# A change to a kernel

A Trainium2 kernel in raw Bass. Each change is traced through the code before it is run; then its result is given, and at the end why.

## The inputs

From the reference program:

~~~python
D_MODEL = 1024
BATCH = 1
SEQ = 1024
DEPTH = 1
N_MIXERS = 3
RMS_EPS = 1e-6
BLOCK = 128
NEG = -1e30
SWA_HEAD_DIM = 64
SWA_HEADS = D_MODEL // SWA_HEAD_DIM
SWA_KV_HEADS = SWA_HEADS // 8
SWA_GROUP = SWA_HEADS // SWA_KV_HEADS
WINDOW = 128
SB_HEAD_DIM = 64
SB_HEADS = D_MODEL // SB_HEAD_DIM
RET_QK_DIM = 256
RET_HEADS = D_MODEL // RET_QK_DIM
RET_V_DIM = 2 * RET_QK_DIM
D_FF = 4 * D_MODEL
N_A = len(range(0, DEPTH, N_MIXERS))
N_B = len(range(1, DEPTH, N_MIXERS))
N_C = len(range(2, DEPTH, N_MIXERS))
DEPTH_2 = 2
GRID_W = 64
CTX_LEN = 256
EPS = 1e-6
A_WIDTH = D_MODEL // 2
A_CONV_W = 31
B_GROUPS = 4
B_WIDTH = D_MODEL // 2
B_GROUP_DIM = B_WIDTH // B_GROUPS
C_WIDTH = D_MODEL // 2
C_CONV_W = 3
HEAD_DIM = 64
N_Q_HEADS = (D_MODEL // 2) // HEAD_DIM
N_KV_HEADS = max(N_Q_HEADS // 4, 1)
Q_GROUP = N_Q_HEADS // N_KV_HEADS
ATT_WIDTH = N_Q_HEADS * HEAD_DIM
KV_WIDTH = N_KV_HEADS * HEAD_DIM
ROPE_BASE = 10000.0
NEG_INF = -1e30
EVEN_MIX = A_WIDTH + B_WIDTH
def setup_inputs(seed=0):
    out = dict(first_inputs(seed))
    for name, value in second_inputs(seed + 1).items():
        if name != "x":
            out[name + "_2"] = value
    return out
def setup_inputs(seed=0):
    import zlib
    import numpy as np
    out = dict(_drawn_inputs(seed))
    spreads = {}
    factors = {'attn_norm': 5.591,
     'mlp_norm': 3.002,
     'final_norm': 2.846,
     'swa_sinks': 10.853,
     'ctx_2': 45.437,
     'c_ctx_2': 2.942,
     'e_norm_2': 8.0,
     'e_b_mod_2': 5.342,
     'e_a_conv_b_2': 8.0,
     'e_a_ln_g_2': 8.0,
     'e_a_ln_b_2': 8.0,
     'e_a_pw_b_2': 8.0,
     'o_norm_2': 7.615,
     'o_b_mod_2': 3.609,
     'o_sink_2': 8.0,
     'final_norm_2': 24.672}
    for name, (base, spread) in spreads.items():
        noise = np.random.default_rng([zlib.crc32(name.encode()), seed]).standard_normal(out[name].shape)
        drawn = base * np.exp(spread * noise) if base else spread * noise
        out[name] = __import__('jax').numpy.asarray(drawn.astype(out[name].dtype))
    for name, factor in factors.items():
        out[name] = (out[name] * factor).astype(out[name].dtype)
    return out
~~~

## The kernel

This version passes the check below. Parts that the changes do not touch are left out, as marked.

~~~python
from contextlib import ExitStack
import concourse.bass as bass
from concourse import mybir
ALU = mybir.AluOpType
ACT = mybir.ActivationFunctionType
F32 = mybir.dt.float32
F32R = mybir.dt.float32r
BF16 = mybir.dt.bfloat16
P = 128
D = 1024
KC = D // P
SEQ = 1024
CTX = 256
TOK = SEQ + CTX
TN = 512
NB = SEQ // P
# ... lines 17 to 20 left out
CONV_OUT = SEQ + PAD + CTX
EPS = 1e-6
STAGES = [("qkv", 10), ("wo", 8), ("mlp", 64), ("ein", 20), ("dft", 6), ("fw", 1), ("pw", 2),
# ... lines 24 to 29 left out
UNITS = _n
PARAMS = [("attn_norm", 8), ("mlp_norm", 8), ("final_norm", 8), ("e_norm", 8), ("o_norm", 8),
          ("final_norm2", 8), ("b_mod", 48), ("conv_w", HALF * TAPS), ("conv_b", 4), ("ln_g", 4),
          ("ln_b", 4), ("pw_b", 4), ("c_conv_w", 12), ("sinks", 16), ("o_sink", 8)]
PC = {}
_n = 0
for _name, _count in PARAMS:
    PC[_name] = _n
    _n += _count
NPAR = _n
# ... lines 40 to 47 left out
def build(nc, t):
# ... lines 49 to 55 left out
    def sem(name):
        return es.enter_context(nc.semaphore(name))
    with es:
        banks = es.enter_context(nc.psum_tensor("banks", [P, 8, TN], F32))
        def bank(b, n=TN):
            return banks[:, b, 0:n]
        at = A_FIX
        par = sb("par", [NPAR], at); at += 4 * NPAR + 32 - (4 * NPAR) % 32
# ... lines 64 to 71 left out
        stat = sb("stat", [5, 3, 8], at); at += 480
# ... lines 73 to 88 left out
        def split_unit(pool, base, i, s):
# ... lines 90 to 92 left out
            pool.tensor_tensor(wH[:, slot, :], wst[:, slot, :], ones[:, 0:1].to_broadcast([P, KC * P]), ALU.mult)\
# ... lines 94 to 97 left out
        def stream(eng, one, lo, hi):
            if (hi - lo) // 2 > 1:
                with eng.Fori(0, (hi - lo) // 2) as i:
                    one(eng, lo, i, 0)
                    one(eng, lo, i, 1)
            elif hi - lo >= 2:
                one(eng, lo, 0, 0)
                one(eng, lo, 0, 1)
            if (hi - lo) % 2:
                one(eng, hi - 1, 0, 0)
        def loads(sp, first, last):
            lo = W0[first] + 3 if W0[first] else 0
            hi = min(W0[last] + dict(STAGES)[last] + 3, UNITS)
            stream(sp, load_unit, lo, hi)
        def splits(pool, first, last):
            lo = W0[first] + 1 if W0[first] else 0
            hi = min(W0[last] + dict(STAGES)[last] + 1, UNITS)
            stream(pool, split_unit, lo, hi)
# ... lines 116 to 146 left out
        class Norm:
            def __init__(self, name, x, tiles, gain, shift, outs, tmp, out32=None, chunks=KC, bank0=0, x_ready=None):
                self.x, self.x_ready, self.tiles, self.chunks, self.bank0 = x, x_ready, tiles, chunks, bank0
                self.gain, self.shift, self.outs, self.out32 = gain, shift, outs, out32
                self.sq = sb(name + "_sq", [4, TN], tmp)
                self.rs = sb(name + "_rs", [len(tiles), TN], tmp + 8 * KB)
                self.v = sb(name + "_v", [3, TN], tmp + 14 * KB)
# ... lines 154 to 161 left out
            def act(self, act):
                C = self.chunks
                for ti, (c0, n) in enumerate(self.tiles):
# ... lines 165 to 172 left out
                    act.activation(self.rs[:, ti, 0:n], bank(self.bank0 + ti, n), ACT.Sqrt, bias=eps[:, 0:1],
                                   scale=1.0 / (C * P)).then_inc(norm_sems["rms_ready"], 1)
                if self.outs is None:
                    return
                for j in range(len(self.tiles) * C):
# ... lines 178 to 180 left out
                    act.activation(self.outs(0, c, ti), self.v[:, j % 3, 0:n], ACT.Identity,
                                   bias=self.shift(c, ti) if self.shift else 0.0).then_inc(norm_sems["hi_ready"], 1)
# ... lines 183 to 188 left out
            def dve(self, dve):
                C = self.chunks
                total = len(self.tiles) * C
                def low(j):
# ... lines 193 to 195 left out
                    H, L = self.outs(0, c, ti).bitcast(F32), self.outs(1, c, ti)
                    if self.shift:
                        dve.scalar_tensor_tensor(L, self.v[:, j % 3, 0:n], self.shift(c, ti), H,
                                                 ALU.add, ALU.subtract).then_inc(norm_sems["ready"], 1)
                    else:
                        dve.tensor_tensor(L, self.v[:, j % 3, 0:n], H, ALU.subtract).then_inc(norm_sems["ready"], 1)
                for ti, (c0, n) in enumerate(self.tiles):
                    self.wait(dve, "rms_ready", ti + 1)
                    dve.reciprocal(self.rs[:, ti, 0:n], self.rs[:, ti, 0:n]).then_inc(norm_sems["rstd_ready"], 1)
                    self.wait(dve, "rstd_ready", ti + 1)
                    for c in range(C):
                        j = ti * C + c
                        if self.outs is None:
                            dve.scalar_tensor_tensor(self.out32(c, ti), self.x(c, ti), self.gain(c, ti),
                                                     self.rs[:, ti, 0:n], ALU.mult, ALU.mult).then_inc(norm_sems["ready"], 1)
# ... lines 211 to 213 left out
                        dve.scalar_tensor_tensor(self.v[:, j % 3, 0:n], self.x(c, ti), self.gain(c, ti),
                                                 self.rs[:, ti, 0:n], ALU.mult, ALU.mult).then_inc(norm_sems["v_ready"], 1)
# ... lines 216 to 219 left out
        def cols(tensor):
# ... lines 221 to 223 left out
        def pcol(name, c):
            return par[:, PC[name] + c:PC[name] + c + 1]
# ... lines 226 to 240 left out
        with nc.Block() as block:
            @block.sync
            def _(sp):
                for c in range(KC):
                    sp.dma_start(h[:, c, :], t["x"][:, c, :]).then_inc(x_loaded, 16)
                sp.dma_start(par[:], t["par"]).then_inc(par_loaded, 16)
# ... lines 247 to 258 left out
            def _(act):
# ... lines 260 to 263 left out
                act.copy(cdsH[:], cds[:]).then_inc(cds_hi, 1)
                def hi(i, s, dst):
                    for ti in range(2):
                        j = (2 * i + s) * 2 + ti
                        act.wait_ge(qkv_done, j + 1)
                        act.copy(dst(ti), bank(s * 2 + ti)).then_inc(qkv_hi, 1)
                with act.Fori(0, 4) as i:
                    for s in range(2):
                        hi(i, s, lambda ti: aH[:, bass.ds(2 * i + s, 1), TN * ti:TN * ti + TN].rearrange("p a n -> p (a n)"))
                hi(4, 0, lambda ti: kH[:, TN * ti:TN * ti + TN])
                hi(4, 1, lambda ti: vT[:, TN * ti:TN * ti + TN])
            @block.vector
            def _(dve):
# ... lines 277 to 281 left out
                dve.tensor_scalar(sink8[:], par[:, PC["sinks"]:PC["sinks"] + 24], 8.0, None, ALU.mult)
                def lo(i, s, H, L):
# ... lines 284 to 287 left out
                            .then_inc(qkv_drained, 1)
                with dve.Fori(0, 4) as i:
                    for s in range(2):
                        lo(i, s, *[(lambda ti, a=a: a[:, bass.ds(2 * i + s, 1), TN * ti:TN * ti + TN]
                                    .rearrange("p a n -> p (a n)")) for a in (aH, aL)])
                lo(4, 0, lambda ti: kH[:, TN * ti:TN * ti + TN], lambda ti: kL[:, TN * ti:TN * ti + TN])
            @block.tensor
            def _(pe):
                pe.sem_inc(units_begun, 1)
                pe.wait_ge(consts_set, 2)
                norm1.pe(pe)
                norm1.wait(pe, "rms_ready", 2)
                linear(pe, W0["qkv"], 10, TILES1, hl(uH, uL), qkv_done, qkv_drained,
                       lambda pe, ti, k: norm1.wait(pe, "ready", ti * KC + k + 1))
        def attention(name, steps, s_tiles, t_tiles, heads, W, QH, QL, KH, KL, vzH, vzL, in1, sink_of,
                      Lat, PTat, nslots, gate=None, vsrc=None, vblocks=0, pre_sp=None, chain_max=False, waits=()):
            S_RING, T_RING, O_BANK = 4, 3, 7
            logits = sb(name + "_logits", [3, heads, W], Lat)
# ... lines 306 to 320 stand in the diff
                offs = [(e[5], e[5] + e[4]) for x in s_tiles(st) for e in x]
                return min(a for a, b in offs), max(b for a, b in offs)
            with nc.Block() as block:
                @block.sync
                def _(sp):
                    pre_sp(sp)
                    if gate:
                        for k in range(N):
                            if k >= 2:
                                sp.wait_ge(gated, k - 1)
                            sp.dma_start(gate["tile"](k % 2), gate["source"](steps[k][0])).then_inc(gate["loaded"][k % 2], 16)
                @block.tensor
                def _(pe):
                    for b in range(vblocks):
                        if b % 4 == 0 and b >= 8:
                            pe.wait_ge(v_lo, b // 4 - 1)
                        m = pe.transpose(banks[:, b // 4 % 2, (b % 4) * P:(b % 4 + 1) * P], vsrc[:, b * P:(b + 1) * P], ident[:])
                        if b % 4 == 3 or b == vblocks - 1:
                            m.then_inc(v_done, 1)
                    pe.wait_ge(v_lo, (vblocks + 3) // 4)
                    for sm, val in waits:
                        pe.wait_ge(sm, val)
                    def score(k, x):
                        g = sidx[k] + x
                        if g >= S_RING:
                            pe.wait_ge(s_free, g - S_RING + 1)
                        n, cg = steps[k]
                        for y, (hs, kv, c, col, w, off, boff) in enumerate(s_tiles(steps[k])[x]):
                            rows = slice(64 * kv, 64 * kv + 64)
                            q = slice(n * P, n * P + P)
                            _, m = mm3(pe, banks[:, g % S_RING, boff:boff + w], QH[rows, c, q], QL[rows, c, q],
                                       KH[rows, col:col + w], KL[rows, col:col + w], True, True)
                        m.then_inc(s_done, 1)
                    def turn(k, x):
                        g = tidx[k] + x
                        kv, vb, off = t_tiles(steps[k])[x]
# ... lines 357 to 363 stand in the diff
                        m.then_inc(t_done, 1)
                    def weigh(k, x):
                        g = tidx[k] + x
                        kv, vb, off = t_tiles(steps[k])[x]
                        last = x == len(t_tiles(steps[k])) - 1
                        if x == 0 and k >= 1:
                            pe.wait_ge(o_lo, k)
                        pe.wait_ge(p_lo, g + 1)
                        _, m = mm3(pe, bank(O_BANK), vzH[:, vb, kv, :], vzL[:, vb, kv, :], pTH[:, g % nslots, :],
# ... lines 373 to 387 stand in the diff
                        n = min(4, vblocks - 4 * b)
                        dve.wait_ge(v_hi, 2 * b + 2)
                        for kv in range(2):
                            f = slice(64 * kv, 64 * kv + 64)
                            m = dve.tensor_tensor(vzL[:, 4 * b:4 * b + n, kv, f],
                                                  banks[:, b % 2, 0:n * P].rearrange("p (b f) -> p b f", b=n)[:, :, f],
                                                  vzH[:, 4 * b:4 * b + n, kv, f].bitcast(F32), ALU.subtract)
                        m.then_inc(v_lo, 1)
                    def logit(k, x):
                        g = sidx[k] + x
                        dve.wait_ge(s_done, g + 1)
                        tiles = s_tiles(steps[k])[x]
                        if tiles[0][5] >= 384:
                            dve.wait_ge(s_free, g)
                        for y, (hs, kv, c, col, w, off, boff) in enumerate(tiles):
                            head = kv * (heads_all // 2) + c
                            if off >= 384:
                                init, acc = stat[:, MX, k % 3, hs:hs + 1], stat[:, MX2, k % 3, hs:hs + 1]
                            else:
                                init = sink8[:, sink_of(head):sink_of(head) + 1]
                                acc = stat[:, MX, k % 3, hs:hs + 1]
                            m = dve.tensor_tensor_reduce(
                                out=logits[:, k % 3, hs, off:off + w], in0=banks[:, g % S_RING, boff:boff + w],
                                in1=in1(head, off, w, steps[k]), scale=1.0, scalar=init, op0=ALU.add, op1=ALU.max,
                                accum_out=acc)
                        m.then_inc(s_free, 1)
                    heads_all = 16 if not chain_max else 8
                    def low(k, x):
                        g = tidx[k] + x
# ... lines 417 to 467 stand in the diff
                        n = min(4, vblocks - 4 * b)
                        act.wait_ge(v_done, b + 1)
                        act.wait_ge(vz_zero, 2)
                        for kv in range(2):
# ... lines 472 to 501 stand in the diff
                    pool.memset(vzL[:].bitcast(F32), 0.0).then_inc(vz_zero, 1)
# ... lines 503 to 512 stand in the diff
        bias_loaded = sem("bias_loaded")
        def s_tiles1(st):
            n, cg = st
            lo = P if n == 0 else 0
            return [[(2 * ci + kv, kv, 4 * cg + ci, (n - 1) * P + lo, 256 - lo, lo, 256 * (ci % 2) + lo)
                     for ci in (c2, c2 + 1)] for c2 in (0, 2) for kv in range(2)]
        def t_tiles1(st):
            n, cg = st
            return [(kv, n - 1 + sblk, sblk * P) for kv in range(2) for sblk in range(1 if n == 0 else 0, 2)]
        attention("swa", [(n, cg) for n in range(NB) for cg in range(2)], s_tiles1, t_tiles1, 8, 256, aH, aL, kH, kL,
                  vz1H, vz1L, lambda head, off, w, st: bias8[:, head, off:off + w], lambda head: head,
                  A_R + 48 * KB, A_R, 5, vsrc=vT, vblocks=NB,
                  pre_sp=lambda sp: sp.dma_start(bias8[:], t["bias8"]).then_inc(bias_loaded, 16),
                  waits=[(bias_loaded, 16)])
        x_again, wo_done, wo_drained = sem("x_again"), sem("wo_done"), sem("wo_drained")
        with nc.Block() as block:
            @block.sync
            def _(sp):
# ... lines 531 to 536 left out
            def _(dve):
                dve.wait_ge(x_again, 16)
                with dve.Fori(0, 4) as i:
                    for s in range(2):
                        for ti in range(2):
                            dve.wait_ge(wo_done, (2 * i + s) * 2 + ti + 1)
                            dst = h[:, bass.ds(2 * i + s, 1), TN * ti:TN * ti + TN].rearrange("p a n -> p (a n)")
                            dve.tensor_tensor(dst, bank(s * 2 + ti), dst, ALU.add).then_inc(wo_drained, 1)
# ... lines 545 to 556 left out
        (cvec_loaded, cvec_silu, up_done, up_drained, a_hi, a_sq, a_lo, down_done, down_drained, mod_sum) = (
            sem(x) for x in ("cvec_loaded cvec_silu up_done up_drained a_hi a_sq a_lo down_done down_drained "
                             "mod_sum").split())
        mod_loaded = [sem(f"mod_loaded{i}") for i in range(MODS)]
        base = W0["mlp"]
        with nc.Block() as block:
# ... lines 563 to 597 left out
            def _(dve):
# ... lines 599 to 602 left out
                with dve.Fori(0, QUARTERS) as q:
                    with dve.Fori(0, 4) as i:
                        for s in range(2):
                            for ti in range(2):
                                j = q * 16 + (2 * i + s) * 2 + ti
                                dve.wait_ge(up_drained, j + 1 + 4)
                                dve.tensor_tensor(asq[:, ti, :], relu[:, ti, :], relu[:, ti, :], ALU.mult).then_inc(a_sq, 1)
                                dve.wait_ge(a_sq, j + 1)
                                dve.wait_ge(a_hi, j + 1)
                                H, L = (a[:, bass.ds(2 * i + s, 1), TN * ti:TN * ti + TN].rearrange("p a n -> p (a n)")
                                        for a in (aH, aL))
                                dve.tensor_tensor(L, asq[:, ti, :], H.bitcast(F32), ALU.subtract).then_inc(a_lo, 1)
                        for m in range(MODS):
                            dve.wait_ge(mod_loaded[m], (q * 4 + i + 1) * 16)
                            n = 12 * q + 3 * i + m
                            for v in range(2):
                                dve.wait_ge(mod_sum, 2 * n + v + 5)
                                dve.scalar_tensor_tensor(
                                    mod_junk[:], mod_w[:, m, :], 1.0, cvec[:, v, :], ALU.mult, ALU.mult,
                                    accum_out=modv[:, bass.ds(12 * q + 3 * i + m, 1), v:v + 1].rearrange("p a n -> p (a n)"))\
                                    .then_inc(mod_sum, 1)
                    with dve.Fori(0, 4) as i:
                        for s in range(2):
                            for ti in range(2):
# ... lines 627 to 629 left out
                                dve.tensor_tensor(dst, bank(4 + s * 2 + ti), dst, ALU.add).then_inc(down_drained, 1)
# ... lines 631 to 666 left out
        def mod_norm(name, layer, tmp, bank0, x_ready):
            return Norm(name, lambda c, ti: tile_of(x, c, ti), TILES2,
                        lambda c, ti: gmod[:, layer, c, vec(ti):vec(ti) + 1],
                        lambda c, ti: modv[:, 24 * layer + c, vec(ti):vec(ti) + 1],
                        lambda part, c, ti: tile_of(u2L if part else u2H, c, ti), tmp, bank0=bank0, x_ready=x_ready)
# ... lines 672 to 680 left out
        (ctx_loaded, x_spilled, mod_ready, mod_step, ein_done, ein_drained, ci_ready, ci_zero, conv_step,
         folded, fold_step, b_hi, b_lo) = (sem(v) for v in (
             "ctx_loaded x_spilled mod_ready mod_step ein_done ein_drained ci_ready ci_zero conv_step folded "
             "fold_step b_hi b_lo").split())
# ... lines 685 to 697 left out
        with nc.Block() as block:
# ... lines 699 to 705 left out
            def _(act):
# ... lines 707 to 719 left out
                with act.Fori(0, 2) as i:
                    for s in range(2):
# ... lines 722 to 726 left out
                        act.copy(bH[:, g, 0:SEQ].rearrange("p a n -> p (a n)"), bf[:]).then_inc(b_hi, 1)
                        act.copy(bH[:, g, SEQ:TOK].rearrange("p a n -> p (a n)"), bt[:, SEQ:TOK]).then_inc(b_hi, 1)
# ... lines 729 to 740 left out
            def _(pool):
# ... lines 742 to 747 left out
                with pool.Fori(0, HALF) as i:
# ... lines 749 to 752 left out
                    pool.tensor_tensor(ci[:, MAIN0:MAIN0 + SEQ], sig[:, 0:SEQ], val[:, 0:SEQ], ALU.mult)
                    pool.tensor_tensor(ci[:, CTX0:CTX0 + CTX], sig[:, SEQ:TOK], val[:, SEQ:TOK], ALU.mult)\
                        .then_inc(ci_ready, 1)
                with pool.Fori(0, 2) as i:
                    for s in range(2):
# ... lines 758 to 762 left out
                        pool.tensor_tensor(bt[:, 0:512], bt[:, 0:512], bt[:, 512:1024], ALU.add).then_inc(fold_step, 1)
                        pool.wait_ge(fold_step, 2 * g + 2)
                        pool.tensor_tensor(bf[:, 512:768], bt[:, 0:256], bt[:, 256:512], ALU.subtract)
                        pool.tensor_tensor(bf[:, 768:1024], bt[:, 0:256], bt[:, 256:512], ALU.add).then_inc(folded, 1)
# ... lines 767 to 769 left out
                        for o, src, n in ((0, bf[:], SEQ), (SEQ, bt[:, SEQ:TOK], CTX)):
                            m = pool.tensor_tensor(bL[:, gg, o:o + n].rearrange("p a n -> p (a n)"), src,
# ... lines 772 to 775 left out
            def _(dve):
                norm3.dve(dve)
                for v in range(2):
                    dve.tensor_tensor(modv[:, :, v], modv[:, :, v], par[:, PC["b_mod"]:PC["b_mod"] + 48], ALU.add)\
                        .then_inc(mod_step, 1)
                dve.wait_ge(mod_step, 2)
                for layer, name in enumerate(("e_norm", "o_norm")):
                    for v in range(2):
                        m = dve.scalar_tensor_tensor(gmod[:, layer, :, v], modv[:, 24 * layer + 8:24 * layer + 16, v], 1.0,
                                                     par[:, PC[name]:PC[name] + 8], ALU.add, ALU.mult)
# ... lines 786 to 789 left out
                with dve.Fori(0, HALF) as c:
                    dve.wait_ge(ci_ready, c + 2)
                    for tap in range(TAPS):
                        src = conv_in[:, bass.ds(c, 1), tap:tap + CONV_OUT].rearrange("p a n -> p (a n)")
                        dst = conv_out[:, bass.ds(c, 1), :].rearrange("p a n -> p (a n)")
                        w = par[:, bass.ds(c * TAPS + (PC["conv_w"] + tap), 1)]
                        if tap == 0:
                            dve.tensor_scalar(dst, src, w, par[:, bass.ds(c + PC["conv_b"], 1)], ALU.mult, ALU.add)\
                                .then_inc(conv_step, 1)
                        else:
                            dve.wait_ge(conv_step, c * TAPS + tap)
                            dve.scalar_tensor_tensor(dst, src, w, dst, ALU.mult, ALU.add).then_inc(conv_step, 1)
# ... lines 802 to 817 left out
        (sum_done, centred, ln_sq_ready, ln_sq_used, ln_rms, ln_rstd, ln_v, ln_silu, s_hi, s_lo, z_done, z_hi,
         z_lo) = (sem("ln_" + v) for v in "sum_done centred sq_ready sq_used rms rstd v silu s_hi s_lo z_done z_hi z_lo".split())
        Z_BANKS = (6, 0)
        jobs = [(ti, c) for ti in range(3) for c in range(HALF)]
        with nc.Block() as block:
# ... lines 823 to 844 left out
            def _(act):
# ... lines 846 to 850 left out
                for z in range(2 * ZC):
                    act.wait_ge(z_done, z + 1)
                    act.copy(zH[:, z // 2, TN * (z % 2):TN * (z % 2) + TN], bank(Z_BANKS[z // 2 % 2] + z % 2)).then_inc(z_hi, 1)
# ... lines 854 to 863 left out
                for j, (ti, c) in enumerate(jobs):
# ... lines 865 to 867 left out
                    act.activation(v, v, ACT.Silu, bias=pcol("ln_b", c)).then_inc(ln_silu, 1)
                    act.wait_ge(ln_silu, j + 1)
                    act.copy(sH[:, c, c0:c0 + n], v).then_inc(s_hi, 1)
            @block.vector
            def _(dve):
                for j, (ti, c) in enumerate(jobs):
# ... lines 874 to 876 left out
                    dve.scalar_tensor_tensor(v, bank(ti, n), -1.0 / 512, v, ALU.mult, ALU.add).then_inc(centred, 1)
# ... lines 878 to 882 left out
                for ti, (c0, n) in enumerate(STILES):
                    dve.wait_ge(ln_rms, ti + 1)
                    dve.reciprocal(rs[:, ti, 0:n], rs[:, ti, 0:n]).then_inc(ln_rstd, 1)
                    dve.wait_ge(ln_rstd, ti + 1)
                    for c in range(HALF):
                        v = conv_out[:, c, c0:c0 + n]
                        dve.scalar_tensor_tensor(v, v, pcol("ln_g", c), rs[:, ti, 0:n], ALU.mult, ALU.mult).then_inc(ln_v, 1)
# ... lines 890 to 910 left out
        with nc.Block() as block:
# ... lines 912 to 980 left out
            def _(act):
                for j, (b, o, n, g, dst, scale) in enumerate(fjobs):
# ... lines 983 to 985 left out
                    act.activation(dst(fH, g), banks[:, b, o:o + n], ACT.Copy, scale=scale).then_inc(f_hi, 1)
                for j, (yc, gc, bias, ti) in enumerate(mjobs):
                    act.wait_ge(mix_v, j + 1)
                    act.copy(tile_of(yH, yc, ti), gv[:, j % 3, 0:TILES2[ti][1]]).then_inc(y_hi, 1)
            @block.vector
            def _(dve):
                for j, (b, o, n, g, dst, scale) in enumerate(fjobs):
                    dve.wait_ge(f_hi, j + 1)
                    dve.scalar_tensor_tensor(dst(fL, g), banks[:, b, o:o + n], scale, dst(fH, g).bitcast(F32), ALU.mult,
                                             ALU.subtract).then_inc(f_lo, 1)
                def low(j):
                    yc, gc, bias, ti = mjobs[j]
# ... lines 998 to 1000 left out
                for j, (yc, gc, bias, ti) in enumerate(mjobs):
# ... lines 1002 to 1007 left out
                    if bias is None:
                        dve.tensor_tensor(gv[:, j % 3, 0:n], bank(j % 6, n), g, ALU.mult).then_inc(mix_v, 1)
                    else:
                        dve.scalar_tensor_tensor(gv[:, j % 3, 0:n], bank(j % 6, n), bias, g, ALU.add, ALU.mult)\
# ... lines 1012 to 1017 left out
        with nc.Block() as block:
# ... lines 1019 to 1027 left out
            def _(dve):
                dve.wait_ge(x_back, 32)
                with dve.Fori(0, 4) as i:
                    for s in range(2):
                        for ti, (c0, n) in enumerate(TILES2):
# ... lines 1033 to 1036 left out
                            dve.scalar_tensor_tensor(dst, bank(s * T3 + ti, n), g, dst, ALU.mult, ALU.add)\
# ... lines 1038 to 1062 left out
        names = ("x2_spilled rope_loaded kv_done k_drained rt_ready rot_done rr_ready rot_v q_hi q_lo q_done kc_hi "
                 "ag_done ag_drained ag_stored cc_done cc_drained cx_done cx_drained cb_done cb_drained cg_done cg_drained "
                 "c_step c_v yc_hi yc_lo prod_zero rt_used").split()
        S = {v: sem("o_" + v) for v in names}
        norm5 = mod_norm("norm5", 1, A_M, 0, None)
        with nc.Block() as block:
# ... lines 1069 to 1084 left out
            def _(pe):
# ... lines 1086 to 1111 left out
                for v in ("cc", "cx", "cb", "cg"):
                    pe.sem_inc(S[v + "_drained"], 2)
                with pe.Fori(0, 4) as i:
                    for y, v in enumerate(("cc", "cx", "cb", "cg")):
# ... lines 1116 to 1118 left out
            def _(act):
                norm5.act(act)
                norm5.wait(act, "ready", 3 * KC)
                def rot_in(n0, ti, done, at, b):
# ... lines 1123 to 1126 left out
                    act.copy(rt[:, ti, :], bank(b)).then_inc(S["rt_ready"], 1)
                def rot_hi(n0, ti, dst):
                    act.wait_ge(S["rot_v"], n0 + ti + 1)
                    act.copy(dst, rv[:, ti, :]).then_inc(S["q_hi"], 1)
# ... lines 1131 to 1133 left out
                act.copy(k2H[:, SEQ:TOK], bank(2, CTX)).then_inc(S["kc_hi"], 1)
                for ti in range(2):
                    rot_hi(0, ti, k2H[:, TN * ti:TN * ti + TN])
                for ti, (c0, n) in enumerate(TILES2):
                    act.wait_ge(S["kv_done"], 4 + ti)
                    act.copy(v2T[:, c0:c0 + n], bank(3 + ti, n)).then_inc(S["k_drained"], 1)
# ... lines 1140 to 1157 left out
                with act.Fori(0, 4) as i:
                    for ti in range(2):
                        act.wait_ge(S["cc_done"], 2 * i + ti + 1)
                        act.wait_ge(S["cx_drained"], 2 * i + 2)
                        act.copy(cc[:, TN * ti:TN * ti + TN], bank(ti)).then_inc(S["cc_drained"], 1)
# ... lines 1163 to 1166 left out
                    for ti in range(2):
                        act.wait_ge(S["c_v"], 2 * i + ti + 3)
                        act.copy(ycH[:, bass.ds(i, 1), TN * ti:TN * ti + TN].rearrange("p a n -> p (a n)"), cw[:, ti, :])\
# ... lines 1170 to 1172 left out
            def _(dve):
# ... lines 1174 to 1177 left out
                def rot(n0, ti):
# ... lines 1179 to 1183 left out
                    dve.tensor_tensor(rr[:, ti, :], bank(6 + ti), rope[:, 1, w], ALU.mult).then_inc(S["rr_ready"], 1)
                    dve.tensor_tensor(rt[:, ti, :], rt[:, ti, :], rope[:, 0, w], ALU.mult).then_inc(S["rt_used"], 1)
                    dve.wait_ge(S["rt_used"], j + 1)
                    dve.wait_ge(S["rr_ready"], j + 3)
                    dve.tensor_tensor(rv[:, ti, :], rt[:, ti, :], rr[:, ti, :], ALU.add).then_inc(S["rot_v"], 1)
# ... lines 1189 to 1198 left out
                with dve.Fori(0, 2) as i:
                    for s in range(2):
# ... lines 1201 to 1203 left out
                        for ti in range(2):
                            H, L = (a[:, bass.ds(2 * i + s, 1), TN * ti:TN * ti + TN].rearrange("p a n -> p (a n)")
# ... lines 1206 to 1213 left out
                with dve.Fori(0, 4) as i:
                    for ti in range(2):
# ... lines 1216 to 1218 left out
                        dve.tensor_tensor(prod[:, 1 + TN * ti:1 + TN * ti + TN], bank(2 + ti), cc[:, TN * ti:TN * ti + TN],
                                          ALU.mult).then_inc(S["cx_drained"], 1)
                    dve.wait_ge(S["cx_drained"], 2 * i + 4)
                    for tap in range(3):
                        w = par[:, bass.ds(3 * i + (PC["c_conv_w"] + tap), 1)]
                        if tap == 0:
                            dve.tensor_scalar(cv[:], prod[:, 0:SEQ], w, None, ALU.mult).then_inc(S["c_step"], 1)
                        else:
                            dve.wait_ge(S["c_step"], 3 * i + tap)
                            dve.scalar_tensor_tensor(cv[:], prod[:, tap:tap + SEQ], w, cv[:], ALU.mult, ALU.add)\
                                .then_inc(S["c_step"], 1)
                    dve.wait_ge(S["c_step"], 3 * i + 3)
                    for ti in range(2):
                        c = cv[:, TN * ti:TN * ti + TN]
                        dve.wait_ge(S["cb_done"], 2 * i + ti + 1)
                        dve.tensor_tensor(c, bank(4 + ti), c, ALU.mult).then_inc(S["cb_drained"], 1)
                    for ti in range(2):
                        dve.wait_ge(S["cb_drained"], 2 * i + ti + 3)
                        dve.wait_ge(S["cg_drained"], 2 * i + ti + 3)
                        dve.tensor_tensor(cw[:, ti, :], cv[:, TN * ti:TN * ti + TN], cs[:, ti, :], ALU.mult).then_inc(S["c_v"], 1)
                    for ti in range(2):
                        H, L = (a[:, bass.ds(i, 1), TN * ti:TN * ti + TN].rearrange("p a n -> p (a n)") for a in (ycH, ycL))
# ... lines 1241 to 1244 left out
        vz2L = sb("vz2L", [10, 2, P], A_M + 10 * KB, F32R)
        gate_tile = sb("gate_tile", [2, HALF, P], A_M + 25 * KB)
        gated_out = sb("gated_out", [HALF, P], A_X + 37 * KB)
        ag_loaded = [sem("ag_loaded0"), sem("ag_loaded1")]
        def span(n):
            return max(n - 1, 0), min(n + 2, NB)
        def s_tiles2(st):
            n, _ = st
            lo, hi = span(n)
            w = (hi - lo) * P
            out = []
            for c2 in (0, 2):
                for ci in (c2, c2 + 1):
                    for kv in range(2):
                        out.append([(2 * ci + kv, kv, ci, lo * P, w, 384 - w, 0)])
                for kv in range(2):
                    out.append([(2 * ci + kv, kv, ci, SEQ, CTX, 384, CTX * (ci % 2)) for ci in (c2, c2 + 1)])
            return out
# ... lines 1263 to 1270 stand in the diff
            return zeros[:, 0:w] if off >= 384 else mask[:, m0:m0 + w]
        attention("win", [(n, 0) for n in range(NB)], s_tiles2, t_tiles2, 8, 640, qH, qL, k2H, k2L, vz2H, vz2L, in1_2,
                  lambda head: 16 + head, A_U, A_U + 60 * KB, 5,
                  gate={"tmp": gated_out[:], "tile": lambda i: gate_tile[:, i], "loaded": ag_loaded,
                        "source": lambda n: ag_d[:, :, n * P:n * P + P]},
                  vsrc=v2T, vblocks=10, pre_sp=lambda sp: None, chain_max=True)
        xo = sb("xo", [KC, SEQ], A_U)
        oout_done, oout_drained, xo_loaded, stored = sem("oout_done"), sem("oout_drained"), sem("xo_loaded"), sem("stored")
        norm6 = Norm("norm6", lambda c, ti: xo[:, c, TN * ti:TN * ti + TN], TILES1, lambda c, ti: pcol("final_norm2", c),
                     None, None, A_M, out32=lambda c, ti: xo[:, c, TN * ti:TN * ti + TN], bank0=4,
                     x_ready=lambda eng, c, ti: eng.wait_ge(oout_drained, 2 * c + ti + 1 + 4))
        with nc.Block() as block:
            @block.sync
            def _(sp):
                sp.dma_start(xo[:], x2_d).then_inc(xo_loaded, 16)
                loads(sp, "oout", "oout")
                for ti in range(2):
                    for c in range(KC):
# ... lines 1289 to 1295 left out
            def _(dve):
                dve.wait_ge(xo_loaded, 16)
                with dve.Fori(0, 4) as i:
                    for s in range(2):
                        for ti in range(2):
# ... lines 1301 to 1303 left out
                            dve.scalar_tensor_tensor(dst, bank(s * 2 + ti), g, dst, ALU.mult, ALU.add)\
# ... lines 1305 to 1346 left out
def head_order(kv_group):
    import numpy as np
    return np.array([(kv * kv_group + c) * 64 + d for c in range(kv_group) for kv in range(2) for d in range(64)])
def layout(a):
# ... lines 1351 to 1387 left out
    cols = [chunked(a["attn_norm"][0]), chunked(a["mlp_norm"][0]), chunked(a["final_norm"]), chunked(a["e_norm_2"][0]),
# ... lines 1389 to 1392 left out
    out["par"] = np.concatenate(cols, 1)
    assert out["par"].shape == (P, NPAR)
# ... lines 1395 to 1411 left out
~~~

## The check

Each version is built for the chip and then run in the instruction-level simulator with its race detector on. The run must end, and the outputs must be finite and agree with the reference within bounds. A version can fail by a data race, a semaphore race, a deadlock, NaN or inf, wrong values, a read of memory that it has not written, or a refusal by the build. The simulator fills memory that was never written with NaN and refuses most reads of bytes that still belong to an earlier tile.

## Change 1, to the kernel above

~~~diff
--- before.py
+++ after.py
@@ -306,15 +306,22 @@
             pTH = sb(name + "_pTH", [nslots, TN], PTat, F32R)
             pTL = sb(name + "_pTL", [nslots, TN], PTat + nslots * 2 * KB, F32R)
             (s_done, s_free, t_done, p_hi, p_lo, pv_done, o_hi, o_lo, neg_ready, exp_done,
-             den_ready, rden_ready, normed, v_done, v_hi, v_lo, vz_zero, step1, gated) = (
+             den_ready, rden_ready, normed0, normed1, v_done, v_hi, v_lo, vz_zero, step1, gated) = (
                 sem(f"{name}_{x}") for x in (
                     "s_done s_free t_done p_hi p_lo pv_done o_hi o_lo neg_ready exp_done "
-                    "den_ready rden_ready normed v_done v_hi v_lo vz_zero step1 gated").split())
+                    "den_ready rden_ready normed0 normed1 v_done v_hi v_lo vz_zero step1 gated").split())
             N = len(steps)
             sidx, tidx = [0], [0]
             for st in steps:
                 sidx.append(sidx[-1] + len(s_tiles(st)))
                 tidx.append(tidx[-1] + len(t_tiles(st)))
+            def slots(k):
+                ns = len(s_tiles(steps[k])) if k < N else 0
+                nt = len(t_tiles(steps[k - 2])) if 2 <= k < N + 2 else 0
+                ne = heads if 1 <= k <= N else 0
+                per = heads if nt <= 2 else 3 if nt == 4 else 2
+                exps = (ne + per - 1) // per
+                return ns, nt, per, exps, max((ns + 1) // 2, nt + 2 if nt else 0, exps + 1, 2)
             MX, MX2, NEG, ES, SUM = range(5)
             mx = MX2 if chain_max else MX
             def ranges(st):
@@ -357,7 +364,9 @@
                         if g >= T_RING:
                             pe.wait_ge(p_lo, g - T_RING + 1)
                         if x == 0:
-                            pe.wait_ge(normed, k + 1)
+                            pe.wait_ge(normed0, k + 1)
+                        if 2 * x == len(t_tiles(steps[k])):
+                            pe.wait_ge(normed1, k + 1)
                         for ci in range(4):
                             m = pe.transpose(banks[:, 4 + g % T_RING, ci * P:ci * P + P],
                                              logits[:, k % 3, 2 * ci + kv, off:off + P], ident[:])
@@ -373,15 +382,15 @@
                                    pTL[:, g % nslots, :], x == 0, last)
                         m.then_inc(pv_done, 1)
                     for k in range(N + 2):
-                        ns = len(s_tiles(steps[k])) if k < N else 0
-                        nt = len(t_tiles(steps[k - 2])) if k >= 2 else 0
-                        for x in range(max(ns, nt + 1 if nt else 0)):
-                            if x < ns:
-                                score(k, x)
+                        ns, nt, _, _, span = slots(k)
+                        for x in range(span):
+                            for y in (2 * x, 2 * x + 1):
+                                if y < ns:
+                                    score(k, y)
                             if x < nt:
                                 turn(k - 2, x)
-                            if nt and 1 <= x <= nt:
-                                weigh(k - 2, x - 1)
+                            if 2 <= x < nt + 2:
+                                weigh(k - 2, x - 2)
                 @block.vector
                 def _(dve):
                     for b in range((vblocks + 3) // 4):
@@ -417,51 +426,58 @@
                         dve.wait_ge(p_hi, g + 1)
                         dve.tensor_tensor(pTL[:, g % nslots, :], bank(4 + g % T_RING), pTH[:, g % nslots, :].bitcast(F32),
                                           ALU.subtract).then_inc(p_lo, 1)
+                    def neg_max(k):
+                        n, cg = steps[k]
+                        s0 = PC["o_sink"] if chain_max else PC["sinks"]
+                        dve.wait_ge(s_free, sidx[k + 1])
+                        dve.tensor_scalar(stat[:, NEG, k % 3, :], stat[:, mx, k % 3, :], -0.125, None, ALU.mult)\
+                            .then_inc(step1, 1)
+                        dve.wait_ge(step1, k + 1)
+                        sk = par[:, s0:s0 + heads_all].rearrange("p (v c) -> p c v", v=2)[:, 4 * cg:4 * cg + 4, :]
+                        dve.tensor_tensor(stat[:, ES, k % 3, :].rearrange("p (c v) -> p c v", v=2),
+                                          stat[:, NEG, k % 3, :].rearrange("p (c v) -> p c v", v=2), sk, ALU.add)\
+                            .then_inc(neg_ready, 1)
+                    def denominators(k):
+                        dve.wait_ge(exp_done, k + 1)
+                        dve.tensor_tensor(stat[:, SUM, k % 3, :], stat[:, SUM, k % 3, :], stat[:, ES, k % 3, :], ALU.add)\
+                            .then_inc(den_ready, 1)
+                        dve.wait_ge(den_ready, k + 1)
+                        dve.reciprocal(stat[:, SUM, k % 3, :], stat[:, SUM, k % 3, :]).then_inc(rden_ready, 1)
+                        dve.wait_ge(rden_ready, k + 1)
+                        lo, hi = ranges(steps[k])
+                        for hs in range(0, heads, 2):
+                            src = logits[:, k % 3, hs, lo:hi]
+                            m = dve.tensor_scalar(src, src, stat[:, SUM, k % 3, hs:hs + 1], None, ALU.mult)
+                        m.then_inc(normed0, 1)
+                    def gate_out(k):
+                        dve.wait_ge(pv_done, tidx[k + 1])
+                        dve.wait_ge(gate["loaded"][k % 2], 16 * (k // 2 + 1))
+                        if k >= 1:
+                            dve.wait_ge(o_lo, k)
+                        dve.tensor_tensor(gate["tmp"], banks[:, O_BANK, :].rearrange("p (c q) -> p c q", c=4),
+                                          gate["tile"](k % 2), ALU.mult).then_inc(gated, 1)
                     def out_low(k):
                         n, cg = steps[k]
                         dve.wait_ge(o_hi, k + 1)
                         dst = [a[:, 4 * cg:4 * cg + 4, n * P:n * P + P] for a in (QH, QL)]
                         src = gate["tmp"] if gate else banks[:, O_BANK, :].rearrange("p (c q) -> p c q", c=4)
                         dve.tensor_tensor(dst[1], src, dst[0].bitcast(F32), ALU.subtract).then_inc(o_lo, 1)
-                    def denominators(k):
-                        dve.wait_ge(exp_done, k + 1)
-                        dve.tensor_tensor(stat[:, SUM, k % 3, :], stat[:, SUM, k % 3, :], stat[:, ES, k % 3, :], ALU.add)\
-                            .then_inc(den_ready, 1)
-                        dve.wait_ge(den_ready, k + 1)
-                        dve.reciprocal(stat[:, SUM, k % 3, :], stat[:, SUM, k % 3, :]).then_inc(rden_ready, 1)
-                    for k in range(N + 2):
-                        ns = len(s_tiles(steps[k])) if k < N else 0
-                        nt = len(t_tiles(steps[k - 2])) if k >= 2 else 0
-                        span = max(ns, nt + 1 if nt else 0)
-                        if span == 0 and 1 <= k <= N:
-                            denominators(k - 1)
+                    for k in range(N + 3):
+                        ns, nt, _, exps, span = slots(k)
                         for x in range(span):
-                            if x < ns:
-                                logit(k, x)
-                            if nt and 1 <= x <= nt:
+                            if x == 0 and k >= 3 and gate:
+                                gate_out(k - 3)
+                            for y in (2 * x, 2 * x + 1):
+                                if y < ns:
+                                    logit(k, y)
+                                    if y == ns - 1:
+                                        neg_max(k)
+                            if x == 0 and k >= 3:
+                                out_low(k - 3)
+                            if 1 <= x <= nt:
                                 low(k - 2, x - 1)
-                            if x == span // 2 and 1 <= k <= N:
+                            if x == exps and 1 <= k <= N:
                                 denominators(k - 1)
-                        if k < N:
-                            n, cg = steps[k]
-                            s0 = PC["o_sink"] if chain_max else PC["sinks"]
-                            dve.wait_ge(s_free, sidx[k + 1])
-                            dve.tensor_scalar(stat[:, NEG, k % 3, :], stat[:, mx, k % 3, :], -0.125, None, ALU.mult)\
-                                .then_inc(step1, 1)
-                            dve.wait_ge(step1, k + 1)
-                            sk = par[:, s0:s0 + heads_all].rearrange("p (v c) -> p c v", v=2)[:, 4 * cg:4 * cg + 4, :]
-                            dve.tensor_tensor(stat[:, ES, k % 3, :].rearrange("p (c v) -> p c v", v=2),
-                                              stat[:, NEG, k % 3, :].rearrange("p (c v) -> p c v", v=2), sk, ALU.add)\
-                                .then_inc(neg_ready, 1)
-                        if k >= 2:
-                            if gate:
-                                dve.wait_ge(pv_done, tidx[k - 1])
-                                dve.wait_ge(gate["loaded"][k % 2], 16 * (k // 2))
-                                if k >= 3:
-                                    dve.wait_ge(o_lo, k - 2)
-                                dve.tensor_tensor(gate["tmp"], banks[:, O_BANK, :].rearrange("p (c q) -> p c q", c=4),
-                                                  gate["tile"](k % 2), ALU.mult).then_inc(gated, 1)
-                            out_low(k - 2)
                 @block.scalar
                 def _(act):
                     for b in range((vblocks + 3) // 4):
@@ -472,30 +488,35 @@
                             f = slice(64 * kv, 64 * kv + 64)
                             act.copy(vzH[:, 4 * b:4 * b + n, kv, f],
                                      banks[:, b % 2, 0:n * P].rearrange("p (b f) -> p b f", b=n)[:, :, f]).then_inc(v_hi, 1)
-                    for k in range(N + 2):
-                        if k >= 2:
-                            for x in range(len(t_tiles(steps[k - 2]))):
+                    for k in range(N + 3):
+                        ns, nt, per, exps, span = slots(k)
+                        for x in range(span):
+                            if x == 0 and k >= 3:
+                                n, cg = steps[k - 3]
+                                if gate:
+                                    act.wait_ge(gated, k - 2)
+                                else:
+                                    act.wait_ge(pv_done, tidx[k - 2])
+                                src = gate["tmp"] if gate else banks[:, O_BANK, :].rearrange("p (c q) -> p c q", c=4)
+                                act.copy(QH[:, 4 * cg:4 * cg + 4, n * P:n * P + P], src).then_inc(o_hi, 1)
+                            if x < nt:
                                 g = tidx[k - 2] + x
                                 act.wait_ge(t_done, g + 1)
                                 if g >= nslots:
                                     act.wait_ge(pv_done, g - nslots + 1)
                                 act.copy(pTH[:, g % nslots, :], bank(4 + g % T_RING)).then_inc(p_hi, 1)
-                            n, cg = steps[k - 2]
-                            if gate:
-                                act.wait_ge(gated, k - 1)
-                            else:
-                                act.wait_ge(pv_done, tidx[k - 1])
-                            src = gate["tmp"] if gate else banks[:, O_BANK, :].rearrange("p (c q) -> p c q", c=4)
-                            act.copy(QH[:, 4 * cg:4 * cg + 4, n * P:n * P + P], src).then_inc(o_hi, 1)
-                        if k < N:
-                            act.wait_ge(neg_ready, k + 1)
-                            act.activation(stat[:, ES, k % 3, :], stat[:, ES, k % 3, :], ACT.Exp)
-                            lo, hi = ranges(steps[k])
-                            for hs in range(heads):
-                                src = logits[:, k % 3, hs, lo:hi]
-                                m = act.activation(src, src, ACT.Exp, bias=stat[:, NEG, k % 3, hs:hs + 1], scale=0.125,
-                                                   accum_out=stat[:, SUM, k % 3, hs:hs + 1])
-                            m.then_inc(exp_done, 1)
+                            if x < exps:
+                                e = k - 1
+                                if x == 0:
+                                    act.wait_ge(neg_ready, e + 1)
+                                    act.activation(stat[:, ES, e % 3, :], stat[:, ES, e % 3, :], ACT.Exp)
+                                lo, hi = ranges(steps[e])
+                                for hs in range(per * x, min(per * x + per, heads)):
+                                    src = logits[:, e % 3, hs, lo:hi]
+                                    m = act.activation(src, src, ACT.Exp, bias=stat[:, NEG, e % 3, hs:hs + 1], scale=0.125,
+                                                       accum_out=stat[:, SUM, e % 3, hs:hs + 1])
+                                if x == exps - 1:
+                                    m.then_inc(exp_done, 1)
                 @block.gpsimd
                 def _(pool):
                     pool.memset(vzH[:].bitcast(F32), 0.0).then_inc(vz_zero, 1)
@@ -503,10 +524,10 @@
                     for k in range(N):
                         pool.wait_ge(rden_ready, k + 1)
                         lo, hi = ranges(steps[k])
-                        for hs in range(heads):
+                        for hs in range(1, heads, 2):
                             src = logits[:, k % 3, hs, lo:hi]
                             m = pool.tensor_scalar(src, src, stat[:, SUM, k % 3, hs:hs + 1], None, ALU.mult)
-                        m.then_inc(normed, 1)
+                        m.then_inc(normed1, 1)
         bias8 = sb("bias8", [16, 256], A_R + 32 * KB)
         vz1H = sb("vz1H", [NB, 2, P], RX + 12 * KB, F32R)
         vz1L = sb("vz1L", [NB, 2, P], RX + 20 * KB, F32R)
@@ -1263,8 +1284,8 @@
         def t_tiles2(st):
             lo, hi = span(st[0])
             w = (hi - lo) * P
-            return [(kv, b, 384 - w + (b - lo) * P) for kv in range(2) for b in range(lo, hi)] + \
-                   [(kv, NB + b, 384 + b * P) for kv in range(2) for b in range(2)]
+            cols = [(b, 384 - w + (b - lo) * P) for b in range(lo, hi)] + [(NB + b, 384 + b * P) for b in range(2)]
+            return [(kv, b, col) for kv in range(2) for b, col in cols]
         def in1_2(head, off, w, st):
             n = st[0]
             m0 = (span(n)[0] - (n - 1)) * P
~~~

### Trace

1. The diff, in order.
- `normed` becomes `normed0` and `normed1`.
- `slots(k)` gives score count, turn count, exps per slot, exp slots and span.
- `turn` waits `normed0` at x = 0 and `normed1` at the halfway tile.
- The PE loop takes two scores per slot, and `weigh` lags `turn` by two slots.
- DVE: `neg_max` moves directly behind the last logit. `denominators` also scales even heads. `gate_out` and `out_low` move to slot 0 of trip k for step k-3, and the loop has N+3 trips.
- ACT: the output copy is for k-3, P copies come one per slot, and exps of k-1 are split over slots.
- Pool scales odd heads only.
- `t_tiles2` puts kv outermost.

2. Names. Both the tuple and the split string hold 20 names in the same order, with `normed0 normed1` at the same position. Each attention call gains one semaphore, so two in all. The total cannot be formed from the printed lines, but the visible names are under the 256 on the core, of which some are reserved. The new `span` is local to each engine function, while `s_tiles2` keeps the outer function `span`. `heads_all` is assigned before `neg_max` is called.

3. Bounds of `slots`. Swa has N = 16 and ns = 4.
- k = 0: nt 0, ne 0, exps 0, span 2.
- k = 1: per 8, exps 1, span 2.
- k = 2, 3: `steps[k-2]` has n = 0, so nt 2, exps 1, span 4.
- k = 4: nt 4, per 3, exps (8+2)//3 = 3 with heads 0-2, 3-5, 6-7, span 6.
- k = 16: ns 0, exps 3, on step 15.
- k = 17: ne 0, nt 4, span 6.
- k = 18: span 2, since `2 <= k < N + 2` fails.

Win has N = 8, ns = 12 and nt 8 or 10. Once nt is nonzero, per is 2, exps 4 and span 10 or 12. At k = 1 exps is 1 and span 6. The span always reaches slot `exps`, the last `low` at slot nt, and the last `weigh` at slot nt+1.

4. Does the halfway wait split the heads correctly? `turn` reads `logits[:, k % 3, 2 * ci + kv, ...]`. DVE scales `range(0, heads, 2)`, which is kv 0; Pool scales `range(1, heads, 2)`, which is kv 1. Swa tiles are kv outermost: nt = 2 switches at x = 1, nt = 4 at x = 2. In win the new list gives for n = 0 blocks 0, 1, 8, 9 per kv, nt 8, switch at x = 4; for n = 1, five per kv, switch at 5. `2 * x == len(...)` meets exactly the first kv 1 tile. Columns for n = 0 are 128, 256, 384, 512, as in the old list. The sum in bank 7 only changes its order, still starting at x == 0 and ending at the last tile.

5. Is the new DVE scaling ordered after its inputs? `exp_done` at k+1 follows the last head's exp on ACT, a strict FIFO. The SUM add is followed by `wait_ge(den_ready, k + 1)`, the reciprocal by `wait_ge(rden_ready, k + 1)`. The Trainium skill says the DRAIN does not protect a same-engine read after write, so that second wait matters for the pointer scalar, and it is present. Operands are SBUF fp32 with a [P,1] scalar, legal on DVE; in-place source and output coincide exactly. Pool's scaling touches disjoint heads and only shares reads of SUM.

6. Could a logits slot be reused too early? During trip k, logit writes slot k%3, exp and scaling use (k-1)%3, turns read (k-2)%3. At k = 3, `logit(3, 0)` overwrites slot 0. It waits `s_done` for score(3,0), which PE issues after all turns of step 0 in trip 2, themselves behind both normed waits. The Trainium skill states that MATMULs start and complete in program order, so the reads and Pool's writes are finished. It closes.

7. Stat slots. `neg_max(3)` writes NEG and ES of slot 0 in trip 3. `denominators(0)` waited `exp_done` 1 in trip 1, so ACT's use of both ended. Pool's SUM reads of step 0 are behind the `normed1` that PE took before score(3,0). ACT writes SUM of slot 0 in trip 4 after `neg_ready` 4, which inherits that chain. The NEG to ES read keeps `wait_ge(step1, k + 1)`. MX is read after `wait_ge(s_free, sidx[k + 1])`, equal to every logit increment so far.

8. PSUM rings. Score tile g waits `s_free` g-3. At PE slot x the two tiles need DVE logits 2x-4 and 2x-3, done in DVE slot x-2. Turn tile g waits `p_lo` g-2, meaning tile g-3 was read by ACT and then DVE, since `low` waits `p_hi`. pTH slot g%5 waits `pv_done` g-4, so tile g-5 was consumed; pTL is written behind `p_hi`. The deeper lag of `weigh` keeps at most three unweighed tiles, less than five. Score, turn and output banks remain 0-3, 4-6 and 7.

9. Does a cycle arise? Middle win trip, slot x:
- PE: scores need DVE slot x-2; turn x needs low x-3, DVE slot x-2; weigh x-2 needs `p_lo` of tile x-2, DVE slot x-1.
- DVE: logits need PE slot x scores; low x-1 needs ACT slot x-1, which needs PE turn x-1.
- ACT: copy x needs PE turn x and weigh x-5, issued in PE slot x-3.
- `denominators(k-1)` at DVE slot exps needs ACT slot exps-1.

All edges go to the same or an earlier slot. Within a slot, PE scores precede its weigh, so DVE logit never waits on a blocked weigh of its own slot: weigh x-2 needs only DVE slot x-1. `normed0` and `normed1` for step k-2 are produced from DVE trip k-1. No cycle is found.

10. The trip boundary. In trip k slot 0, `gate_out(k-3)` waits `pv_done` tidx[k-2]. PE finishes those weighs in trip k-1 slot nt+1, fed by low at DVE slot nt of that trip, already issued. ACT waits `gated` k-2, which is this increment, then raises `o_hi`; DVE's `out_low(k-3)` waits `o_hi` k-2 after two logits that PE issues first. PE's weigh(k-2,0) in slot 2 waits `o_lo` k-2, given by this very `out_low`. The ungated ACT copy waits `pv_done` tidx[k-2] before reading bank 7. No value is off by one.

11. Gate buffers. `gate_out(2)` waits loaded[0] at 32. SP issued load 2 after `gated` 1, and load 4 needs `gated` 3, so two loads never share one semaphore in flight. `gate["tmp"]` is rewritten only after `o_lo` k, behind ACT's `o_hi`. In win the last trip k = 10 handles step 7; in swa k = 18 handles step 15. Every output is written.

12. Is Q overwritten early? The copy for step k-3 writes its own n and cg columns. Scores of that step completed before `pv_done`, and later steps read other Q columns. It closes.

13. Weighing: no fault follows from the printed lines. The riskiest new access is PE's transposing of kv 0 heads while Pool still scales the odd ones; `pe.wait_ge(normed1, k + 1)` at the halfway tile closes it, along with the kv-outer `t_tiles2`. The forecast is that the version passes.

Verdict before the run: it passes the check (chance of passing: 90 in 100).

### Result

The version passed the check.

## Why change 1 passed

A near version failed with a data race:

~~~text
RaceCondition: Single-core race (core 0)
READ(win_logits_8797) without proper synchronization with prior op WRITE(win_logits_8797) which is Pool instruction #406, but this READ is only synchronized with Pool instructions through #405.
Prior Instruction I-10919 :  PL TensorScalarPtr wait:S[win_rden_ready]>=1 out=[dt.float32@win_logits_8797_set+768:[[15360, 128], [1, 512]]] in=[dt.float32@win_logits_8797_set+768:[[15360, 128], [1, 512]], dt.float32@stat_58_set+97:[[120, 128], [1, 1]]] op0=AluOpType.mult reverse0=False op1=AluOpType.bypass reverse1=False apply_transpose=False is_tensor_scalar_addr=False is_scalar_tensor_tensor=False is_tensor_tensor_scan=False negate_second_output=False 
[cut]
~~~

From that version to this one:

~~~diff
--- before.py
+++ after.py
@@ -1285,6 +1285,6 @@
             lo, hi = span(st[0])
             w = (hi - lo) * P
-            return [(kv, b, 384 - w + (b - lo) * P) for kv in range(2) for b in range(lo, hi)] + \
-                   [(kv, NB + b, 384 + b * P) for kv in range(2) for b in range(2)]
+            cols = [(b, 384 - w + (b - lo) * P) for b in range(lo, hi)] + [(NB + b, 384 + b * P) for b in range(2)]
+            return [(kv, b, col) for kv in range(2) for b, col in cols]
         def in1_2(head, off, w, st):
             n = st[0]
~~~

The riskiest change splits one wait on `normed` in two. DVE scales the even heads and raises `normed0`; Pool scales `range(1, heads, 2)` and raises `normed1`. PE's `turn` reads heads `2 * ci + kv`, but waits for `normed1` only when `2 * x == len(t_tiles(steps[k]))`. From the code, this is sound only if every kv 1 tile lies in the second half. `return [(kv, b, col) for kv in range(2) for b, col in cols]` ensures that: at n = 0 there are 8 tiles, tiles 0 to 3 are kv 0, and the wait stands at tile 4. `t_tiles1` was already ordered by kv.

The near version differs only in that list. Its order at n = 0 was two kv 0 window tiles, two kv 1 window tiles, then the context tiles, so tile 2 read odd heads before the wait at tile 4. The message names Pool's unordered write at offset 768 = 640 + 128, which is slot 0, head 1, columns from 128, with scalar `stat` offset 97 (SUM, head 1). It is Pool's first scaling of win step 0. The reader is not printed; it is likely the transpose of tile 2, whose `off` is 128. Before the change, one `normed` wait at x = 0 covered all heads.

On a chip. No chip run of this version is shown, and a pass in the simulator leaves that open.

The trace in hindsight. The forecast was right. Step 4 decided it: it matched head parity with kv and ran the new list to the switch at x = 4 and x = 5. Step 13 named the `normed1` wait and the kv-outer `t_tiles2` that guard this access, and the near version's race confirms that choice. Step 3 is false where it says of win "Once nt is nonzero, per is 2, exps 4": at k = 9, nt is 8 but `ne` is 0, so exps is 0. Step 9's "weigh x-2 needs only DVE slot x-1" is false for a first tile with k >= 1, which also waits for `o_lo`, raised by `out_low` in DVE slot 0; step 10 adds it. Step 10's "after two logits" fails in trips with ns 0, such as win k = 8 to 10. The pass settles the cycle and ring doubts of steps 8 to 10 for the simulator only.

To carry over. When one completion wait is split between two producers and the second wait is placed by position in a list, check that no earlier entry of any such list reads the second producer's data.
